# A change to a kernel

A Trainium2 kernel in raw Bass. Each change is traced through the code before it is run; then its result is given, and at the end why.

## The inputs

From the reference program:

~~~python
D_MODEL = 1024
BATCH = 1
SEQ = 512
DEPTH = 1
N_META = 16
BLOCK = 128
PAD = BLOCK - N_META
HEAD_DIM = 64
N_HEADS_A = 8
N_KV_A = 2
GROUP_A = N_HEADS_A // N_KV_A
WINDOW = 128
N_HEADS_B = 8
T5_BUCKETS = 32
T5_MAX_DIST = 128
PEER_HEADS = 8
PEER_NKEYS = 128
PEER_EXPERTS = PEER_NKEYS * PEER_NKEYS
PEER_DQ = 256
PEER_TOPK = 16
PEER_CHUNK = 128
LN_EPS = 1e-5
NEG = -1e30
DEEPNORM_ALPHA = (2 * DEPTH) ** 0.25
DEEPNORM_BETA = (8 * DEPTH) ** -0.25
FORGET_BIAS = 3.0
W_QA = N_HEADS_A * HEAD_DIM
W_KA = N_KV_A * HEAD_DIM
W_B = N_HEADS_B * HEAD_DIM
IN_SIZES = (W_QA, W_KA, W_KA, W_B, W_B, W_B, N_HEADS_B, D_MODEL, D_MODEL)
IN_VALUE_COLS = (False, False, True, False, False, True, False, False, False)
IN_COLS = W_QA + 2 * W_KA + 3 * W_B + N_HEADS_B + 2 * D_MODEL
kernel_name = 'hybrid_swa_fox_peer_block'
_drawn_inputs = setup_inputs
def setup_inputs(seed: int = 0) -> dict:
    key = jax.random.key(seed)
    ks = jax.random.split(key, 24)
    f32 = jnp.float32
    D = D_MODEL
    beta = DEEPNORM_BETA
    nrm = lambda k, shape, s: jax.random.normal(k, shape, f32) * s
    x = nrm(ks[0], (BATCH, SEQ, D), 1.0)
    meta_tokens = nrm(ks[1], (N_META, D), 1.0)
    emb_ln_g = 1.0 + nrm(ks[2], (D,), 0.02)
    emb_ln_b = nrm(ks[3], (D,), 0.02)
    rel_bias = nrm(ks[4], (T5_BUCKETS, N_HEADS_A), 0.5)
    in_keys = jax.random.split(ks[5], len(IN_SIZES))
    w_in = jnp.concatenate(
        [nrm(kk, (DEPTH, D, n), D ** -0.5 * (beta if isv else 1.0))
         for kk, n, isv in zip(in_keys, IN_SIZES, IN_VALUE_COLS)], axis=-1)
    b_in = nrm(ks[6], (DEPTH, IN_COLS), 0.02)
    f0 = W_QA + 2 * W_KA + 3 * W_B
    b_in = b_in.at[:, f0:f0 + N_HEADS_B].add(FORGET_BIAS)
    attn_sinks = nrm(ks[7], (DEPTH, N_HEADS_A), 0.5)
    w_pa = nrm(ks[8], (DEPTH, W_QA, D), W_QA ** -0.5 * beta)
    w_pb = nrm(ks[9], (DEPTH, W_B, D), W_B ** -0.5 * beta)
    w_o = nrm(ks[10], (DEPTH, D, D), D ** -0.5 * beta)
    ln1_g = 1.0 + nrm(ks[11], (DEPTH, D), 0.02)
    ln1_b = nrm(ks[12], (DEPTH, D), 0.02)
    peer_wq = nrm(ks[13], (DEPTH, D, PEER_HEADS * PEER_DQ), D ** -0.5)
    peer_subkeys = nrm(ks[14], (DEPTH, PEER_HEADS, 2, PEER_NKEYS, PEER_DQ // 2), (PEER_DQ // 2) ** -0.5)
    peer_u = nrm(ks[15], (DEPTH, PEER_EXPERTS, D), D ** -0.5 * beta)
    peer_v = nrm(ks[16], (DEPTH, PEER_EXPERTS, D), beta)
    ln2_g = 1.0 + nrm(ks[17], (DEPTH, D), 0.02)
    ln2_b = nrm(ks[18], (DEPTH, D), 0.02)
    return {'x': x, 'meta_tokens': meta_tokens, 'emb_ln_g': emb_ln_g, 'emb_ln_b': emb_ln_b,
            'rel_bias': rel_bias, 'w_in': w_in, 'b_in': b_in, 'attn_sinks': attn_sinks,
            'w_pa': w_pa, 'w_pb': w_pb, 'w_o': w_o, 'ln1_g': ln1_g, 'ln1_b': ln1_b,
            'peer_wq': peer_wq, 'peer_subkeys': peer_subkeys, 'peer_u': peer_u, 'peer_v': peer_v,
            'ln2_g': ln2_g, 'ln2_b': ln2_b}
def setup_inputs(seed=0):
    import zlib
    import numpy as np
    out = dict(_drawn_inputs(seed))
    spreads = {}
    factors = {'meta_tokens': 21.143,
     'rel_bias': 3.852,
     'attn_sinks': 64.0,
     'ln2_g': 8.243,
     'ln2_b': 8.334}
    for name, (base, spread) in spreads.items():
        noise = np.random.default_rng([zlib.crc32(name.encode()), seed]).standard_normal(out[name].shape)
        drawn = base * np.exp(spread * noise) if base else spread * noise
        out[name] = __import__('jax').numpy.asarray(drawn.astype(out[name].dtype))
    for name, factor in factors.items():
        out[name] = (out[name] * factor).astype(out[name].dtype)
    return out
~~~

## The kernel

This version passes the check below. Parts that the changes do not touch are left out, as marked.

~~~python
from contextlib import ExitStack
import numpy as np
import concourse.bass as bass
from concourse import mybir
P = 128
D = 1024
SEQ = 512
META = 16
COLS = SEQ + META
HALF = COLS // 2
KT = D // P
NBLK = SEQ // P
HEADS = 8
HD = 64
NKEYS = 128
TOPK = 16
BUCKETS = 32
EPS = 1e-5
ALPHA = 2.0 ** 0.25
NEG = -1e30
LOWEST = -3.0e38
GATE_SCALE = 2.0 ** 15
RING = 4
N_PROJ = 19
N_MERGE = 24
N_OUT = 8
N_PQ = 16
FIRST_MERGE = N_PROJ
N_GATE = 2 * (KT - 1)
FIRST_MIX = FIRST_MERGE + N_GATE
FIRST_OUT = FIRST_MERGE + N_MERGE
FIRST_PQ = FIRST_OUT + N_OUT
FIRST_U = FIRST_PQ + N_PQ
FIRST_V = FIRST_U + NKEYS
UNITS = 2 * NBLK * HEADS
EXTRA = 16
PARTS = P // EXTRA
DENSE = SEQ - P - EXTRA
LAST = FIRST_V + NKEYS
PADDED = 64
CHUNK = 8
BATCHES = DENSE // CHUNK
STORED = 16
STORES = DENSE // STORED
VGROUP = 8
GATHERS = 7
SLOTS = HEADS * TOPK
MORE = SLOTS // PARTS
COLUMNS = SLOTS + MORE
NEAR, FAR_COLS = 4, 4
CANDS = NEAR * TOPK + (TOPK - NEAR) * FAR_COLS
DECODE = [4, 16, 48, 84]
TURN = [None, 21, 57, 93]
BATCH_AT = [23 + 2 * b for b in range(16)] + [59 + 2 * b for b in range(16)] + [95 + b for b in range(14)]
LOW_BY_ACT = 32
SEARCHES = sorted([(FIRST_PQ + 4 + 2 * h, FIRST_PQ + 5 + 2 * h, 0, h) for h in range(HEADS)] +
# ... lines 57 to 59 left out
UNIT_FIRST = [first for first, _, _, _ in SEARCHES]
UNIT_SECOND = [second for _, second, _, _ in SEARCHES]
DOT, AXPY = 0, 1
HALF_SLOTS = SLOTS // 2
ITEMS = ([(DOT, j) for j in range(HALF_SLOTS)] +
# ... lines 65 to 69 left out
DOTS_DONE = [max(i + 1 for i, it in enumerate(ITEMS) if it == (DOT, j)) for j in range(COLUMNS)]
COEF = 16
# ... lines 72 to 102 left out
AHEAD = 3
ITEMS_AT = [0]
# ... lines 105 to 110 left out
ALU = mybir.AluOpType
ACT = mybir.ActivationFunctionType
AX = mybir.AxisListType
C_ID, C_MASK, C_IOTA, C_IOTA16, C_EPS, C_ONE, C_SUM = 0, 128, 256, 384, 400, 401, 402
C_COLS = 402 + EXTRA
class Chain:
    def __init__(self, eng, sem):
        self.eng, self.sem, self.n, self.past = eng, sem, 0, 0
    def mark(self, ins):
        ins.then_inc(self.sem, 1)
        self.n += 1
    def settle(self):
        self.eng.wait_ge(self.sem, self.n + self.past)
    def settle_apart(self, memset, spare):
        self.settle()
        memset(spare, 0.0)
    def link(self, ins):
        self.mark(ins)
        self.settle()
    def loop(self, i, each):
        self.start, self.each, self.past = self.n, each, i * each
    def end(self, times):
        assert self.n - self.start == self.each, (self.n - self.start, self.each)
        self.n = self.start + self.each * times
        self.past = 0
def unit_of(u):
    window = u < UNITS // 2
    n, h = (u % (UNITS // 2)) // HEADS, u % HEADS
    tile, half = (h % 4, h // 4) if window else (h // 2, h % 2)
    return window, n, h, tile, half
def pieces_of(u):
    window, n, _, _, _ = unit_of(u)
    if window:
        return [(0, META, None), (META, P, 0)] if n == 0 else [(0, P, n - 1), (P, P, n)]
    return [(0, META, None)] + [(META + P * b, P, b) for b in range(n + 1)]
def width_of(u):
    c, k, _ = pieces_of(u)[-1]
    return c + k
PAIRED = UNITS // 2
STEPS = [(u, u + 1) for u in range(0, PAIRED, 2)] + [(u,) for u in range(PAIRED, UNITS)]
N_STEPS = len(STEPS)
def placed(s):
    return [(u, i * width_of(u)) for i, u in enumerate(STEPS[s])]
def pieces_at(s):
    return [(u, first + c, keys, b) for u, first in placed(s) for c, keys, b in pieces_of(u)]
def has_meta(s):
    return sum(b is None for _, _, _, b in pieces_at(s))
TILES = [4] * 16 + [2] * 16 + [3, 3, 2, 2, 2, 2, 2, 0] + [0] * 8
def tiles_before(s):
    return sum(TILES[:s])
def slab_ended(s):
    done, before = tiles_before(s + 1) // KT, tiles_before(s) // KT
    return done - 1 if 0 <= s < N_STEPS and done > before else None
def block_ended(s):
    return STEPS[s][-1] // HEADS if 0 <= s < N_STEPS and STEPS[s][-1] % HEADS == HEADS - 1 else None
def build(nc, x, meta, consts, buckets, outside, norm_cols, b_cols, rel_bias, sinks, w_proj, w_merge, w_out,
          w_pq, subkeys, u_exp, v_exp, u_rows, norm_rows, out):
    ctx = ExitStack()
    with ctx:
        def sem(name):
            return ctx.enter_context(nc.semaphore(name))
        def place(stack, **specs):
            return [stack.enter_context(nc.sbuf_tensor(n, s, t)) for n, (s, t) in specs.items()]
# ... lines 174 to 177 left out
        hT_hi, hT_lo = place(ctx, hT_hi=([P, KT, COLS], F32R), hT_lo=([P, KT, COLS], F32R))
        ident = cst[:, C_ID:C_ID + P]
# ... lines 180 to 252 left out
        psS = ctx.enter_context(nc.psum_tensor("psS", [P, 2, 2 * SEQ], F32))
        psT = ctx.enter_context(nc.psum_tensor("psT", [P, 2 * SEQ], F32))
        psO = ctx.enter_context(nc.psum_tensor("psO", [P, 2, SEQ], F32))
        banks = [psS[:, 0, 0:SEQ], psS[:, 0, SEQ:], psS[:, 1, 0:SEQ], psS[:, 1, SEQ:],
                 psT[:, 0:SEQ], psT[:, SEQ:], psO[:, 0, :], psO[:, 1, :]]
        def out_bank(m):
            return (m + 4) % KT
        wide = [psS[:, 0, :], psS[:, 1, :], psT[:, :], psO[:, :, :].rearrange("p o q -> p (o q)")]
        w_dram = nc.dram_tensor("w_dram", [P, HEADS, 3 * P], F32).ap()
        c_dram = nc.dram_tensor("c_dram", [HEADS, COLS], F32).ap()
        sc_dram = nc.dram_tensor("sc_dram", [NBLK, P, 2 * HEADS * NKEYS], F32).ap()
        gelu_dram = nc.dram_tensor("gelu_dram", [NKEYS, P, DENSE], F32).ap()
        gates_dram = nc.dram_tensor("gates_dram", [NKEYS // VGROUP, P, STORES, VGROUP * STORED], F32).ap()
        idx_dram = nc.dram_tensor("idx_dram", [EXTRA, SLOTS], U32).ap()
        g_dram = nc.dram_tensor("g_dram", [EXTRA, SLOTS], F32).ap()
        v_rows = v_exp.rearrange("b a d -> (b a) d")
        cst_in, bias_in, x_in, keys_in = sem("cst_in"), sem("bias_in"), [sem(f"x_in{t}") for t in range(5)], sem("keys_in")
        landed = [sem(f"landed{r}") for r in range(RING)]
        hi_done, lo_done, slab_used = sem("hi_done"), sem("lo_done"), sem("slab_used")
        std_done, norm_done, turned, xT_done, hT_hi_done, hT_lo_done = (
            sem("std_done"), sem("norm_done"), sem("turned"), sem("xT_done"), sem("hT_hi_done"), sem("hT_lo_done"))
        evacuated = sem("evacuated")
        z_done, soft_done, c_done, c_out, ck_in, c_turned = (
            sem("z_done"), sem("soft_done"), sem("c_done"), sem("c_out"), sem("ck_in"), sem("c_turned"))
        w_mm, w_done, w_stored, biasA_in = sem("w_mm"), sem("w_done"), sem("w_stored"), sem("biasA_in")
# ... lines 278 to 307 left out
        act_step, dve_step = sem("act_step"), sem("dve_step")
        block = ctx.enter_context(nc.Block())
        def staging(q):
            return (q + STORES) % 2
        stores_of = [sum(staging(q) == r for q in range(STORES)) for r in range(2)]
        def slab_source(n):
            if n < FIRST_MERGE:
                return w_proj[n]
            if n < FIRST_OUT:
                return w_merge[n - FIRST_MERGE]
            if n < FIRST_PQ:
                return w_out[n - FIRST_OUT]
            if n < FIRST_U:
                return w_pq[n - FIRST_PQ]
            if n < FIRST_V:
                return u_exp[n - FIRST_U]
            return v_exp[n - FIRST_V]
        def load(sp, n):
            if n >= RING:
                sp.wait_ge(lo_done, n - RING + 1)
            sp.dma_start(raw[:, n % RING, :], slab_source(n)).then_inc(landed[n % RING], 16)
        def split_hi(act, n):
            act.wait_ge(landed[n % RING], 16 * (n // RING + 1))
            if n >= RING:
                act.wait_ge(slab_used, n - RING + 1)
            nc.scalar.activation(hi[:, n % RING, :], raw[:, n % RING, :], ACT.Copy).then_inc(hi_done, 1)
        def split_lo(dve, n):
            dve.wait_ge(hi_done, n + 1)
            nc.vector.tensor_tensor(lo[:, n % RING, :], raw[:, n % RING, :], hi[:, n % RING, :].bitcast(F32),
                                    ALU.subtract).then_inc(lo_done, 1)
        def pq_bank(q):
            return banks[(0, 2, 6, 7)[q]] if q < 4 else banks[2 * (q % 2)]
        def split_product(out_ap, w_h, w_l, x_h, x_l, start, stop):
            nc.tensor.matmul(out_ap, w_h, x_l, start=start, stop=False)
            nc.tensor.matmul(out_ap, w_l, x_h, start=False, stop=False)
            return nc.tensor.matmul(out_ap, w_h, x_h, start=False, stop=stop)
        def slab_parts(slot, k):
            return hi[:, slot, k * P:(k + 1) * P], lo[:, slot, k * P:(k + 1) * P]
        def gate_input(v):
            half = N_GATE // 2
            return early_gates[:, v, :] if v < half else late_gates[:, v - half, :]
        def exp_count(s):
            return sum(2 if unit_of(u)[0] else 1 for step in STEPS[:s + 1] for u in step)
        def meta_count(s):
            return sum(has_meta(t) > 0 for t in range(s + 1))
# ... lines 353 to 431 left out
        def _(act):
# ... lines 433 to 520 left out
            for k in range(KT):
                act.wait_ge(unit_done, k + 1)
                gain, shift = ncol[:, 2 * KT + k:2 * KT + k + 1], ncol[:, 3 * KT + k:3 * KT + k + 1]
                nc.scalar.activation(hT_hi[:, k, 0:SEQ], unit_h[:, k % 2, :], ACT.Identity, scale=gain,
                                     bias=shift).then_inc(hT_hi_done, 1)
                nc.scalar.activation(acc[:, k, :], unit_h[:, k % 2, :], ACT.Identity, scale=gain,
                                     bias=shift).then_inc(h_done, 1)
            act.wait_ge(keys_in, 16)
            nc.scalar.activation(sk_hi[:, :, :], sk_raw[:, :, :], ACT.Copy).then_inc(sk_hi_done, 1)
            for q in range(N_PQ + 1):
                if q < N_PQ:
                    n = FIRST_PQ + q
                    split_hi(act, n + AHEAD)
                    act.wait_ge(slab_used, n + 1)
                    if q >= 2:
                        act.wait_ge(sc_mm, q - 1)
                    nc.scalar.activation(pq_hi[:, q % 2, :], pq_bank(q), ACT.Copy).then_inc(pq_hi_done, 1)
                if q >= 1:
                    act.wait_ge(sc_mm, q)
                    if q >= 3:
                        act.wait_ge(sc_out[(q - 1) % 2], 16 * ((q - 1) // 2))
                    nc.scalar.activation(sc[:, (q - 1) % 2, :], banks[4 + (q - 1) % 4], ACT.Copy).then_inc(sc_done, 1)
            def gate_exp(t):
                act.wait_ge(less_done, t + 1)
                nc.scalar.activation(best[:, t % 2, :], best[:, t % 2, :], ACT.Exp).then_inc(g_exp_done, 1)
            def rows_of_first_block():
                act.wait_ge(row_turned, 1)
                nc.scalar.activation(h_row[:, :], wide[2], ACT.Copy)
                nc.scalar.activation(h_more, wide[3].rearrange("p (k d) -> p k d", k=KT), ACT.Copy)
                nc.scalar.activation(y_row[:, :], wide[2], ACT.Copy, scale=ALPHA).then_inc(row_done, 1)
            def evacuate_batch(b):
                act.wait_ge(G_mm, b + 1)
                chunk, part = b // (STORED // CHUNK), b % (STORED // CHUNK)
                if part == 0 and chunk >= 2:
                    act.wait_ge(first_out[staging(chunk)], 16 * (chunk // 2))
                    act.wait_ge(gates_out[staging(chunk)], 16 * (chunk // 2))
                nc.scalar.activation(gates[:, staging(chunk), :, part * CHUNK:(part + 1) * CHUNK],
                                     wide[2 + b % 2].rearrange("p (c b) -> p b c", c=CHUNK), ACT.Copy,
                                     scale=1.0 / GATE_SCALE).then_inc(G_act, 1)
            def store_chunk(q):
                act.wait_ge(G_act, (q + 1) * (STORED // CHUNK))
                r = staging(q)
                for groups, sent in ((slice(0, 2), first_out), (slice(2, NKEYS // VGROUP), gates_out)):
                    act.dma_start(gates_dram[groups, :, q, :].rearrange("g a k -> a g k"),
                                  gates[:, r, groups.start * VGROUP:groups.stop * VGROUP, :].rearrange(
                                      "a (g b) t -> a g (b t)", b=VGROUP)).then_inc(sent[r], 16)
            def hot_low_parts(b):
                r, at = b % 2, b * CHUNK % P
                act.wait_ge(hotAB_done, b + 1)
                for c in range(CHUNK):
                    last = nc.scalar.activation(hotG_lo[:, r, c // 2, :, c % 2], hotAB[:, r, CHUNK // 2 + c // 2, :, c % 2],
                                                ACT.Copy,
                                                scale=gT_lo[:, at + c:at + c + 1])
                last.then_inc(hot_lo_done, 1)
            def store_last_block():
                act.wait_ge(g_done, NBLK - 1)
                act.dma_start(idx_dram, idx_last[P - EXTRA:P, :]).then_inc(more_out, 16)
                act.dma_start(g_dram, best[P - EXTRA:P, (NBLK - 1) % 2, :]).then_inc(more_out, 16)
            def load_more():
                act.wait_ge(more_out, 32)
                act.dma_start(idx[:, SLOTS:COLUMNS], idx_dram.rearrange("t (s c) -> (t s) c", s=PARTS)).then_inc(
                    more_idx_in, 16)
                act.dma_start(g_row[:, SLOTS:COLUMNS], g_dram.rearrange("t (s c) -> (t s) c", s=PARTS)).then_inc(
                    more_g_in, 16)
            def gelu_of_dots(c):
                act.wait_ge(item_done, DOTS_DONE[COEF * (c + 1) - 1])
                cols = slice(COEF * c, COEF * (c + 1))
                nc.scalar.activation(coef[:, cols], dots[:, cols], ACT.Gelu).then_inc(coef_done, 1)
            def norm_of_row_std(cols):
                nc.scalar.activation(rs2[:, 0, cols], mv2[:, cols, 1], ACT.Sqrt, bias=eps).then_inc(std2_done, 1)
            split_hi(act, FIRST_U + AHEAD)
            act.wait_ge(h_done, KT)
# ... lines 593 to 596 left out
            for s in range(2 * NKEYS):
                v = s - NKEYS
                if v + AHEAD >= 0 and v + AHEAD < NKEYS:
                    w = v + AHEAD
                    act.wait_ge(act_done, w + 1)
                    if w >= RING:
                        act.wait_ge(slab_used, FIRST_V + w - RING + 1)
                    nc.scalar.activation(act_hi[:, w % RING, :], act_t[:, w % RING, :], ACT.Copy).then_inc(ahi_done, 1)
                if s < NKEYS:
                    act.wait_ge(slab_used, FIRST_U + s + 1)
                    if s >= RING:
                        act.wait_ge(gelu_out[s % RING], 16 * (s // RING))
                    nc.scalar.activation(gelu[:, s % RING, :], banks[s % RING][:, 0:DENSE], ACT.Gelu).then_inc(gelu_done, 1)
                if s + RING < 2 * NKEYS:
                    split_hi(act, FIRST_U + s + RING)
# ... lines 612 to 618 left out
                if s in TURN:
                    act.wait_ge(idx_turned, TURN.index(s))
                    nc.scalar.activation(gT_hi[:, :], banks[5][:, 0:P], ACT.Copy, scale=GATE_SCALE).then_inc(gT_hi_done, 1)
                if (stored_chunks + 1) * (STORED // CHUNK) <= evacuated_batches:
                    store_chunk(stored_chunks)
# ... lines 624 to 641 left out
        def _(dve):
            own = Chain(dve, dve_step)
            V = nc.vector
            def newton(y, var, t1):
                own.link(V.tensor_tensor(t1, y, y, ALU.mult))
                own.link(V.scalar_tensor_tensor(t1, var, EPS, t1, ALU.add, ALU.mult))
                own.link(V.tensor_scalar(t1, t1, -0.5, 1.5, ALU.mult, ALU.add))
                own.link(V.tensor_tensor(y, y, t1, ALU.mult))
            own.link(V.memset(mv[:, :, :], 1.0))
            for t in range(NBLK + 1):
                rows = P if t < NBLK else META
                dve.wait_ge(x_in[t], 16)
                for c in range(2):
                    own.mark(V.bn_stats(stats[0:rows, t, 6 * c:6 * c + 6], xin[0:rows, t, c * 512:(c + 1) * 512]))
                own.settle()
                own.mark(V.bn_aggr(mv[0:rows, t, :], stats[0:rows, t, :]))
            own.settle()
            own.link(V.tensor_copy(rs[:, 1, :], mv[:, :, 1]))
            dve.wait_ge(cst_in, 48)
            V.tensor_copy(rs[:, 2, :], mv[:, :, 0]).then_inc(norm_done, 1)
            dve.wait_ge(std_done, 1)
            own.link(V.reciprocal(rs[:, 3, :], rs[:, 0, :]))
            newton(rs[:, 3, :], rs[:, 1, :], rs[:, 2, :])
            for t in range(NBLK + 1):
                rows = P if t < NBLK else META
                V.tensor_scalar(xin[0:rows, t, :], xin[0:rows, t, :], mv[0:rows, t, 0:1], rs[0:rows, 3, t:t + 1],
                                ALU.subtract, ALU.mult).then_inc(norm_done, 1)
            for k in range(KT):
                dve.wait_ge(xT_done, k + 1)
                dve.wait_ge(hT_hi_done, k + 1)
                V.tensor_tensor(hT_lo[:, k, :], xT[:, k % 2, :], hT_hi[:, k, :].bitcast(F32),
                                ALU.subtract).then_inc(hT_lo_done, 1)
                if k < AHEAD:
                    split_lo(dve, k)
            V.memset(ones[:, :], 1.0).then_inc(ones_set, 1)
            dve.wait_ge(bias_in, 64)
            dve.wait_ge(w_mm, 1)
            V.tensor_tensor(wrow[:, 0, :], psO[0:HEADS, 0, 0:3 * P], wrow[:, 1, :], ALU.add).then_inc(w_done, 1)
            own.link(V.tensor_scalar(snk[:, 1, :], snk[:, 0, :], -1.0, None, ALU.mult))
            for n in range(N_PROJ):
                split_lo(dve, n + AHEAD)
                dve.wait_ge(slab_used, n + 1)
                bias = bcol[:, n:n + 1]
                def halves(v):
                    return v.rearrange("p (b c) -> p b c", b=2)
                ps = halves(psS[:, n % 2, :])[:, :, 0:HALF]
                if n == 0:
                    V.tensor_scalar(halves(logf[:, 0, :]), ps[0:HEADS], bias[0:HEADS, :], None, ALU.add).then_inc(z_done, 1)
                    dve.wait_ge(z_done, 1)
                    V.tensor_scalar(logf[:, 4, :], logf[:, 0, :], 0.0, None, ALU.min).then_inc(evacuated, 1)
                    continue
                if 1 <= n <= 4 or 7 <= n <= 10:
                    dst = (qaT[:, n - 1, :] if n <= 4 else qbT[:, n - 7, :])
                    V.tensor_scalar(dst, psS[:, n % 2, 0:SEQ], bias, HD ** -0.5, ALU.add, ALU.mult).then_inc(evacuated, 1)
                else:
                    dst = kaT[:, :] if n == 5 else vT[:, 0, :] if n == 6 else (
                        kbT[:, n - 11, :] if n <= 14 else vT[:, n - 14, :])
                    if n == 5 or 11 <= n <= 14:
                        V.tensor_scalar(dst[:, 0:META], ps[:, 1, HALF - META:], bias, None, ALU.add)
                        V.tensor_scalar(dst[:, META:META + HALF], ps[:, 0, :], bias, None, ALU.add)
                        V.tensor_scalar(dst[:, META + HALF:], ps[:, 1, 0:HALF - META], bias, None,
                                        ALU.add).then_inc(evacuated, 1)
                    else:
                        V.tensor_scalar(halves(dst), ps, bias, None, ALU.add).then_inc(evacuated, 1)
                if n == 3:
                    dve.wait_ge(soft_done, 1)
                    own.mark(V.memset(logf[:, 1, :], 1.0))
                    own.link(V.tensor_tensor(logf[:, 4, :], logf[:, 4, :], logf[:, 3, :], ALU.subtract))
                    own.link(V.tensor_tensor_scan(logf[:, 5, SEQ:COLS], logf[:, 1, SEQ:COLS], logf[:, 4, SEQ:COLS],
                                                  0.0, ALU.mult, ALU.add))
                    V.tensor_tensor_scan(logf[:, 5, 0:SEQ], logf[:, 1, 0:SEQ], logf[:, 4, 0:SEQ],
                                         logf[:, 5, COLS - 1:COLS], ALU.mult, ALU.add).then_inc(c_done, 1)
                if n == 8:
                    dve.wait_ge(c_turned, 1)
                    own.link(V.tensor_copy(cq[:, :, :].rearrange("p n h -> p (n h)"), psO[:, 1, 0:NBLK * HEADS]))
            dve.wait_ge(biasA_in, 16)
            dve.wait_ge(ck_in, 16)
            for s in range(N_STEPS + 4):
                last_step = 1 <= s <= N_STEPS
                if last_step:
                    u0, u1 = STEPS[s - 1][0], STEPS[s - 1][-1] + 1
                def sum_done():
                    if last_step:
                        dve.wait_ge(exp_done, exp_count(s - 1))
                        if unit_of(u0)[0]:
                            r0 = rsum[:, 0, u0:u1]
                            own.mark(V.tensor_tensor(r0, r0, sexp[:, u0:u1], ALU.add))
                def invert_sum():
                    if last_step:
                        own.mark(V.reciprocal(rsum[:, 1, u0:u1], rsum[:, 0, u0:u1]))
                if s < N_STEPS:
                    u, count = STEPS[s][0], len(STEPS[s])
                    window, n, h, tile, half = unit_of(u)
                    L = width_of(u)
                    S = psS[:, s % 2, 0:count * L].rearrange("p (g k) -> p g k", g=count)
                    dve.wait_ge(s_mm, s + 1)
                    if window:
# ... lines 739 to 746 left out
                    else:
# ... lines 748 to 755 left out
                        own.settle()
                        V.tensor_reduce(nmax[:, u:u + count], S, AX.X, ALU.max, negate=True).then_inc(nmax_done, 1)
                else:
                    sum_done()
# ... lines 760 to 771 left out
                if w is not None:
                    dve.wait_ge(o_hi_done, w + 1)
                    cols = slice((w % NBLK) * P, (w % NBLK + 1) * P)
                    V.tensor_tensor(oT_lo[:, w // NBLK, :, cols], psO[:, w % 2, :].rearrange("p (t q) -> p t q", t=4),
                                    oT_hi[:, w // NBLK, :, cols].bitcast(F32), ALU.subtract).then_inc(o_lo_done, 1)
            for m in range(KT):
                last = FIRST_MIX + m if m < KT - 1 else FIRST_OUT - 1
                for n in range(FIRST_MIX + m, last + 1):
                    split_lo(dve, n + AHEAD)
                dve.wait_ge(slab_used, last + 1)
                dve.wait_ge(gate_done, 2 * m + 2)
                if m >= 2:
# ... lines 784 to 786 left out
                own.settle()
                V.tensor_tensor(mix[:, m % 2, 0, :], mix[:, m % 2, 0, :], mix[:, m % 2, 1, :], ALU.add).then_inc(mix_done, 1)
                dve.wait_ge(m_hi_done, m + 1)
                V.tensor_tensor(m_lo[:, m, :], mix[:, m % 2, 0, :], m_hi[:, m, :].bitcast(F32),
                                ALU.subtract).then_inc(m_lo_done, 1)
            def half_stats(c):
                dve.wait_ge(r_turned, c + 1)
                for t in range(NBLK):
                    ins = V.bn_stats(stats1[:, t, 6 * c:6 * c + 6], banks[4 + t])
                    if t < NBLK - 1:
                        own.mark(ins)
                ins.then_inc(r_stats_done, 1)
                dve.wait_ge(r_stats_done, c + 1)
            for m in range(KT):
                split_lo(dve, FIRST_OUT + m + AHEAD)
                own.link(V.tensor_tensor(acc[:, m, :], hT_hi[:, m, 0:SEQ].bitcast(F32), hT_lo[:, m, 0:SEQ].bitcast(F32),
                                         ALU.add))
                dve.wait_ge(slab_used, FIRST_OUT + m + 1)
                V.scalar_tensor_tensor(acc[:, m, :], acc[:, m, :], ALPHA, psS[:, m % 2, 0:SEQ],
                                       ALU.mult, ALU.add).then_inc(r_done, 1)
                if m == KT // 2 + 1:
                    half_stats(0)
# ... lines 809 to 816 left out
            newton(rs1[:, 3, :], rs1[:, 1, :], rs1[:, 2, :])
            V.scalar_tensor_tensor(rs1[:, 4, :], mv1[:, :, 0], -1.0, rs1[:, 3, :], ALU.mult, ALU.mult).then_inc(rs1_done, 1)
            for t in range(NBLK):
                V.tensor_scalar(diag[:, t, :], ident, rs1[:, 3, t:t + 1], None, ALU.mult).then_inc(diag_done, 1)
            dve.wait_ge(spread_done, 2)
            for k in range(KT + 1):
                if k < KT:
                    own.link(V.tensor_tensor(acc[:, k, :], acc[:, k, :], banks[1], ALU.mult))
                    if k >= 2:
                        dve.wait_ge(h_done, k - 1)
                    V.tensor_tensor(unit_h[:, k % 2, :], acc[:, k, :], banks[3], ALU.add).then_inc(unit_done, 1)
                if k >= 1:
                    dve.wait_ge(h_done, k)
                    V.tensor_tensor(hT_lo[:, k - 1, 0:SEQ], acc[:, k - 1, :], hT_hi[:, k - 1, 0:SEQ].bitcast(F32),
                                    ALU.subtract).then_inc(hT_lo_done, 1)
            dve.wait_ge(sk_hi_done, 1)
            V.tensor_tensor(sk_lo[:, :, :], sk_raw[:, :, :], sk_hi[:, :, :].bitcast(F32), ALU.subtract).then_inc(sk_done, 1)
# ... lines 834 to 878 left out
            def heads_of(v):
                return v.rearrange("p (u k) -> p u k", k=TOPK)
# ... lines 881 to 938 left out
            def turned_keys(t):
                dve.wait_ge(idx_turned, t)
                if t > 1:
                    dve.wait_ge(hot_lo_done, (t - 1) * (P // CHUNK))
                own.mark(V.tensor_copy(iabT[:, :, 0, :], banks[4][:, 0:P].rearrange("p (b c) -> p b c", c=CHUNK)))
                own.mark(V.tensor_copy(iabT[:, :, 1, :], banks[4][:, P:2 * P].rearrange("p (b c) -> p b c", c=CHUNK)))
                dve.wait_ge(gT_hi_done, t)
                own.mark(V.scalar_tensor_tensor(gT_lo[:, :], banks[5][:, 0:P], GATE_SCALE, gT_hi[:, :],
                                                ALU.mult, ALU.subtract))
                own.settle()
# ... lines 949 to 953 left out
                def spread(v):
                    return v.rearrange("p (q c) -> p q c", c=2).unsqueeze(2).to_broadcast([P, v.shape[1] // 2, NKEYS, 2])
# ... lines 956 to 965 left out
            def weights_of_dots(c):
                dve.wait_ge(coef_done, c + 1)
                if COEF * c == SLOTS:
                    dve.wait_ge(more_g_in, 16)
                cols = slice(COEF * c, COEF * (c + 1))
                own.mark(V.tensor_tensor(coef[:, cols], coef[:, cols], g_row[:, cols], ALU.mult))
            def item(i):
# ... lines 973 to 985 left out
                if j == SLOTS:
                    V.tensor_scalar(y_more[:, :], row, coef[:, j:j + 1], None, ALU.mult).then_inc(item_done, 1)
                    return
                total = y_row if j < SLOTS else y_more
                if j > 0:
                    dve.wait_ge(item_done, max(a + 1 for a, it in enumerate(ITEMS) if it == (AXPY, j - 1)))
                V.scalar_tensor_tensor(total[:, :], row, coef[:, j:j + 1], total[:, :],
                                       ALU.mult, ALU.add).then_inc(item_done, 1)
            def at_position(n):
                for k in range(NBLK * HEADS):
                    if UNIT_FIRST[k] == n:
                        top_first(k)
                    if UNIT_SECOND[k] == n:
                        top_second(k)
# ... lines 1000 to 1012 left out
            for s in range(2 * NKEYS):
# ... lines 1014 to 1016 left out
                if 0 <= v + AHEAD < NKEYS:
# ... lines 1018 to 1029 left out
                    V.tensor_tensor(act_t[:, w % RING, :].rearrange("p (q t) -> p q t", t=STORED),
                                    gel_in[:, w % RING, :].rearrange("p (q t) -> p q t", t=STORED),
                                    gate_in[g % 2][:, :, at:at + STORED], ALU.mult).then_inc(act_done, 1)
                if 0 <= v + 2 < NKEYS:
                    w = v + 2
                    dve.wait_ge(ahi_done, w + 1)
                    if w >= RING:
                        dve.wait_ge(slab_used, FIRST_V + w - RING + 1)
                    V.tensor_tensor(act_lo[:, w % RING, :], act_t[:, w % RING, :], act_hi[:, w % RING, :].bitcast(F32),
                                    ALU.subtract).then_inc(alo_done, 1)
# ... lines 1040 to 1056 left out
            def row_stats(t, source):
                for c in range(2):
                    own.mark(V.bn_stats(stats2[:, t, 6 * c:6 * c + 6], source[:, c * 512:(c + 1) * 512]))
                own.settle()
                own.mark(V.bn_aggr(mv2[:, t, :], stats2[:, t, :]))
            def row_var(cols):
                own.settle()
                V.tensor_copy(rs2[:, 1, cols], mv2[:, cols, 1]).then_inc(var2_done, 1)
            def row_gain(t, source):
                own.mark(V.scalar_tensor_tensor(tok[:, t, :], source, mv2[:, t, 0:1], gain_shift[:, 0, :],
                                                ALU.subtract, ALU.mult))
            def row_rs(cols, count):
                dve.wait_ge(var2_done, count)
                dve.wait_ge(std2_done, count)
                own.link(V.reciprocal(rs2[:, 3, cols], rs2[:, 0, cols]))
                newton(rs2[:, 3, cols], rs2[:, 1, cols], rs2[:, 2, cols])
            def row_shift(t):
                V.scalar_tensor_tensor(tok[:, t, :], tok[:, t, :], rs2[:, 3, t:t + 1], gain_shift[:, 1, :],
                                       ALU.mult, ALU.add).then_inc(tok_done, 1)
            dve.wait_ge(item_done, len(ITEMS))
            row_stats(0, y_row)
# ... lines 1078 to 1082 left out
            for m in range(KT):
                dve.wait_ge(v_mm, m + 1)
                V.scalar_tensor_tensor(acc[:, m, P:], acc[:, m, P:], ALPHA, banks[out_bank(m)][:, 0:SEQ - P],
                                       ALU.mult, ALU.add).then_inc(y_added, 1)
            for t in range(1, NBLK):
                dve.wait_ge(out_turned, t)
                row_stats(t, wide[(t + 1) % NBLK])
            row_var(slice(1, NBLK))
            for t in range(1, NBLK):
                row_gain(t, wide[(t + 1) % NBLK])
            row_rs(slice(1, NBLK), 2)
            for t in range(1, NBLK):
                row_shift(t)
        @block.tensor
        def _(pe):
            mm, turn = nc.tensor.matmul, nc.tensor.transpose
            def slab(n, slot, out_ap, x_h, x_l, ks, ends=(True, True)):
                for a, (k, kx) in enumerate(ks):
                    wh, wl = slab_parts(slot, k)
                    last = split_product(out_ap, wh, wl, x_h(kx), x_l(kx), ends[0] and a == 0,
                                         ends[1] and a == len(ks) - 1)
                return last
            def tokens(k):
                return hT_hi[:, k, 0:SEQ]
            def tokens_lo(k):
                return hT_lo[:, k, 0:SEQ]
            all_k = [(k, k) for k in range(KT)]
            pe.wait_ge(cst_in, 48)
            pe.wait_ge(norm_done, NBLK + 2)
            for k in range(KT):
                if k >= 2:
                    pe.wait_ge(xT_done, k - 1)
                for t in range(NBLK):
                    turn(psS[:, k % 2, t * P:(t + 1) * P], xin[:, t, k * P:(k + 1) * P], ident)
                turn(psS[:, k % 2, SEQ:COLS], xin[0:META, NBLK, k * P:(k + 1) * P],
                     ident[0:META, 0:META]).then_inc(turned, 1)
            pe.wait_ge(bias_in, 64)
            mm(psO[0:HEADS, 0, 0:3 * P], relb[:, :], buck[:, :], start=True, stop=True).then_inc(w_mm, 1)
            pe.wait_ge(xT_done, KT)
            for n in range(N_PROJ):
                pe.wait_ge(lo_done, n + 1)
                if n >= 2:
                    pe.wait_ge(evacuated, n - 1)
                if 1 <= n <= 4 or 7 <= n <= 10:
                    last = slab(n, n % RING, psS[:, n % 2, 0:SEQ], tokens, tokens_lo, all_k)
                else:
                    for b in range(2):
                        half = slice(b * HALF, (b + 1) * HALF)
                        if n == 0 and b == 0:
                            for k in range(KT):
                                pe.wait_ge(hT_lo_done, k + 1)
                                slab(n, 0, psS[:, 0, 0:HALF], lambda k: hT_hi[:, k, half], lambda k: hT_lo[:, k, half],
                                     [(k, k)], ends=(k == 0, k == KT - 1))
                            continue
                        last = slab(n, n % RING, psS[:, n % 2, b * SEQ:b * SEQ + HALF], lambda k: hT_hi[:, k, half],
                                    lambda k: hT_lo[:, k, half], all_k)
                last.then_inc(slab_used, 1)
                if n == 6:
                    pe.wait_ge(c_done, 1)
                    for b in range(NBLK):
                        last = turn(psO[:, 1, b * HEADS:(b + 1) * HEADS], logf[:, 5, b * P:(b + 1) * P],
                                    ident[0:HEADS, 0:HEADS])
                    last.then_inc(c_turned, 1)
            pe.wait_ge(evacuated, N_PROJ)
            for b in range(NBLK + 1):
                if 2 <= b < NBLK:
                    pe.wait_ge(v_ready, b - 1)
                for f in range(5):
                    if b < NBLK:
                        last = turn(psS[:, b % 2, f * P:(f + 1) * P], vT[:, f, b * P:(b + 1) * P], ident)
                    else:
                        last = turn(psT[0:META, f * P:(f + 1) * P], vT[:, f, SEQ:COLS], ident)
                last.then_inc(v_turned, 1)
            pe.wait_ge(v_ready, NBLK + 1)
            def key_runs(u):
                runs = []
                for c, width, b in pieces_of(u):
                    k = 0 if b is None else META + b * P
                    if runs and runs[-1][2] == k:
                        runs[-1] = (*runs[-1][:2], k + width)
                    else:
                        runs.append((c, k, k + width))
                c, k0, k1 = runs[-1]
                if c + k1 - k0 > SEQ:
                    runs[-1:] = [(c, k0, k0 + SEQ - c), (SEQ, k0 + SEQ - c, k1)]
                return runs
            for s in range(-1, N_STEPS + 2):
# ... lines 1170 to 1183 left out
                for done in range(tiles_before(max(s, 0)), tiles_before(s + 1)):
                    v, k = done // KT, done % KT
                    if k == 0:
                        pe.wait_ge(lo_done, FIRST_MERGE + v + 1)
                        if v >= 2:
                            pe.wait_ge(gate_in_done, v - 1)
                    last = slab(FIRST_MERGE + v, (FIRST_MERGE + v) % RING, psS[:, v % 2, SEQ:], tokens, tokens_lo,
                                [(k, k)], ends=(k == 0, k == KT - 1))
                    if k == KT - 1:
                        last.then_inc(slab_used, 1)
                if 1 <= s <= N_STEPS:
                    pe.wait_ge(p_done, s)
# ... lines 1196 to 1231 left out
            for m in range(KT):
                for j in (range(3) if m == KT - 1 else (2,)):
                    n = FIRST_MIX + m + (j if m == KT - 1 else 0)
                    pe.wait_ge(lo_done, n + 1)
                    if j < 2:
                        last = slab(n, n % RING, psS[:, m % 2, j * SEQ:(j + 1) * SEQ], tokens, tokens_lo, all_k)
                    else:
                        if m >= 2:
                            pe.wait_ge(mix_done, m - 1)
                        for e in range(2):
                            last = slab(n, n % RING, banks[4 + 2 * (m % 2) + e], lambda k: oT_hi[:, e, k, :],
                                        lambda k: oT_lo[:, e, k, :], [(4 * e + k, k) for k in range(4)])
                    last.then_inc(slab_used, 1)
            pe.wait_ge(ones_set, 1)
            def turn_sum(k):
                pe.wait_ge(r_done, k + 1)
                if k == KT // 2:
                    pe.wait_ge(r_stats_done, 1)
                for t in range(NBLK):
                    at = k % (KT // 2) * P
                    last = turn(banks[4 + t][:, at:at + P], acc[:, k, t * P:(t + 1) * P], ident)
                if k % (KT // 2) == KT // 2 - 1:
                    last.then_inc(r_turned, 1)
            pe.wait_ge(gate_done, 2 * KT)
            for m in range(N_OUT):
                n = FIRST_OUT + m
                pe.wait_ge(lo_done, n + 1)
                pe.wait_ge(m_lo_done, KT)
                if m >= 2:
                    pe.wait_ge(r_done, m - 1)
                slab(n, n % RING, psS[:, m % 2, 0:SEQ], lambda k: m_hi[:, k, :], lambda k: m_lo[:, k, :],
                     all_k).then_inc(slab_used, 1)
                if m >= 1:
                    turn_sum(m - 1)
# ... lines 1266 to 1272 left out
            for q in range(3):
                pe.wait_ge(lo_done, FIRST_PQ + q + 1)
            for k in range(KT):
                pe.wait_ge(hT_lo_done, KT + k + 1)
                for q in range(3):
                    n = FIRST_PQ + q
# ... lines 1279 to 1298 left out
            def dense(k):
                return hT_hi[:, k, P:P + DENSE]
            def dense_lo(k):
                return hT_lo[:, k, P:P + DENSE]
            def gate_matrices(b):
                r = b % 2
                pe.wait_ge(hot_done, b + 1)
                pe.wait_ge(hot_lo_done, b + 1)
                if b >= 2:
                    pe.wait_ge(G_act, b - 1)
                for c in range(CHUNK):
                    dst = banks[4 + 2 * r + c // 4][:, (c % 4) * P:(c % 4 + 1) * P]
                    q, s = c // 2, c % 2
                    mm(dst, hotAB[:, r, q, :, s], hotG_hi[:, r, q, :, s], start=True, stop=False)
                    last = mm(dst, hotAB[:, r, q, :, s], hotG_lo[:, r, q, :, s], start=False, stop=True)
                last.then_inc(G_mm, 1)
            def turn_keys(t):
                pe.wait_ge(g_done, t)
                pe.wait_ge(row_done, 1)
                if t > 1:
                    pe.wait_ge(G_act, (t - 1) * (P // CHUNK))
                turn(banks[4][:, 0:P], keys[:, 0, :], ident)
                turn(banks[4][:, P:2 * P], keys[:, 1, :], ident)
                turn(banks[5][:, 0:P], best[:, t % 2, :], ident).then_inc(idx_turned, 1)
# ... lines 1323 to 1389 left out
def tiles(w):
    k, f = w.shape
    return w.reshape(k // P, P, f // P, P).transpose(2, 1, 0, 3)
def kernel(x, meta_tokens, emb_ln_g, emb_ln_b, rel_bias, w_in, b_in, attn_sinks, w_pa, w_pb, w_o,
# ... lines 1394 to 1414 left out
    bias = a["b_in"][0]
# ... lines 1416 to 1431 left out
    for name, v in ins.items():
        v = np.ascontiguousarray(v)
        arrays[f"in_{name}"] = v
        args.append(nc.dram_tensor(f"in_{name}", v.shape, mybir.dt.from_np(v.dtype), kind="ExternalInput").ap())
    out = nc.dram_tensor("out_0", (SEQ, D), F32, kind="ExternalOutput").ap()
# ... lines 1437 to 1440 left out
~~~

## The check

Each version is built for the chip and then run in the instruction-level simulator with its race detector on. The run must end, and the outputs must be finite and agree with the reference within bounds. A version can fail by a data race, a semaphore race, a deadlock, NaN or inf, wrong values, a read of memory that it has not written, or a refusal by the build. The simulator fills memory that was never written with NaN and refuses most reads of bytes that still belong to an earlier tile.

## Change 1, to the kernel above

~~~diff
--- before.py
+++ after.py
@@ -22,6 +22,7 @@
 GATE_SCALE = 2.0 ** 15
 RING = 4
 N_PROJ = 19
+N_EARLY = 3
 N_MERGE = 24
 N_OUT = 8
 N_PQ = 16
@@ -666,25 +667,23 @@
                 rows = P if t < NBLK else META
                 V.tensor_scalar(xin[0:rows, t, :], xin[0:rows, t, :], mv[0:rows, t, 0:1], rs[0:rows, 3, t:t + 1],
                                 ALU.subtract, ALU.mult).then_inc(norm_done, 1)
+            for n in range(N_EARLY):
+                split_lo(dve, n)
             for k in range(KT):
                 dve.wait_ge(xT_done, k + 1)
                 dve.wait_ge(hT_hi_done, k + 1)
                 V.tensor_tensor(hT_lo[:, k, :], xT[:, k % 2, :], hT_hi[:, k, :].bitcast(F32),
                                 ALU.subtract).then_inc(hT_lo_done, 1)
-                if k < AHEAD:
-                    split_lo(dve, k)
             V.memset(ones[:, :], 1.0).then_inc(ones_set, 1)
-            dve.wait_ge(bias_in, 64)
-            dve.wait_ge(w_mm, 1)
-            V.tensor_tensor(wrow[:, 0, :], psO[0:HEADS, 0, 0:3 * P], wrow[:, 1, :], ALU.add).then_inc(w_done, 1)
-            own.link(V.tensor_scalar(snk[:, 1, :], snk[:, 0, :], -1.0, None, ALU.mult))
             for n in range(N_PROJ):
                 split_lo(dve, n + AHEAD)
                 dve.wait_ge(slab_used, n + 1)
                 bias = bcol[:, n:n + 1]
                 def halves(v):
                     return v.rearrange("p (b c) -> p b c", b=2)
-                ps = halves(psS[:, n % 2, :])[:, :, 0:HALF]
+                whole = psT[:, :] if n == 0 else psS[:, n % 2, :]
+                square = banks[5 + n] if 1 <= n < N_EARLY else psS[:, n % 2, 0:SEQ]
+                ps = halves(whole)[:, :, 0:HALF]
                 if n == 0:
                     V.tensor_scalar(halves(logf[:, 0, :]), ps[0:HEADS], bias[0:HEADS, :], None, ALU.add).then_inc(z_done, 1)
                     dve.wait_ge(z_done, 1)
@@ -692,7 +691,7 @@
                     continue
                 if 1 <= n <= 4 or 7 <= n <= 10:
                     dst = (qaT[:, n - 1, :] if n <= 4 else qbT[:, n - 7, :])
-                    V.tensor_scalar(dst, psS[:, n % 2, 0:SEQ], bias, HD ** -0.5, ALU.add, ALU.mult).then_inc(evacuated, 1)
+                    V.tensor_scalar(dst, square, bias, HD ** -0.5, ALU.add, ALU.mult).then_inc(evacuated, 1)
                 else:
                     dst = kaT[:, :] if n == 5 else vT[:, 0, :] if n == 6 else (
                         kbT[:, n - 11, :] if n <= 14 else vT[:, n - 14, :])
@@ -711,6 +710,11 @@
                                                   0.0, ALU.mult, ALU.add))
                     V.tensor_tensor_scan(logf[:, 5, 0:SEQ], logf[:, 1, 0:SEQ], logf[:, 4, 0:SEQ],
                                          logf[:, 5, COLS - 1:COLS], ALU.mult, ALU.add).then_inc(c_done, 1)
+                if n == N_EARLY + 2:
+                    dve.wait_ge(bias_in, 64)
+                    dve.wait_ge(w_mm, 1)
+                    V.tensor_tensor(wrow[:, 0, :], psO[0:HEADS, 0, 0:3 * P], wrow[:, 1, :], ALU.add).then_inc(w_done, 1)
+                    own.link(V.tensor_scalar(snk[:, 1, :], snk[:, 0, :], -1.0, None, ALU.mult))
                 if n == 8:
                     dve.wait_ge(c_turned, 1)
                     own.link(V.tensor_copy(cq[:, :, :].rearrange("p n h -> p (n h)"), psO[:, 1, 0:NBLK * HEADS]))
@@ -1108,32 +1112,44 @@
                 return hT_lo[:, k, 0:SEQ]
             all_k = [(k, k) for k in range(KT)]
             pe.wait_ge(cst_in, 48)
-            pe.wait_ge(norm_done, NBLK + 2)
-            for k in range(KT):
-                if k >= 2:
-                    pe.wait_ge(xT_done, k - 1)
-                for t in range(NBLK):
-                    turn(psS[:, k % 2, t * P:(t + 1) * P], xin[:, t, k * P:(k + 1) * P], ident)
-                turn(psS[:, k % 2, SEQ:COLS], xin[0:META, NBLK, k * P:(k + 1) * P],
-                     ident[0:META, 0:META]).then_inc(turned, 1)
-            pe.wait_ge(bias_in, 64)
-            mm(psO[0:HEADS, 0, 0:3 * P], relb[:, :], buck[:, :], start=True, stop=True).then_inc(w_mm, 1)
+            for k in range(KT + 1):
+                if k < KT:
+                    if k >= 2:
+                        pe.wait_ge(xT_done, k - 1)
+                    for t in range(NBLK):
+                        if k == 0:
+                            pe.wait_ge(norm_done, t + 2)
+                        turn(psS[:, k % 2, t * P:(t + 1) * P], xin[:, t, k * P:(k + 1) * P], ident)
+                    if k == 0:
+                        pe.wait_ge(norm_done, NBLK + 2)
+                    turn(psS[:, k % 2, SEQ:COLS], xin[0:META, NBLK, k * P:(k + 1) * P],
+                         ident[0:META, 0:META]).then_inc(turned, 1)
+                if k >= 1:
+                    j = k - 1
+                    if j == 0:
+                        pe.wait_ge(lo_done, N_EARLY)
+                    pe.wait_ge(hT_lo_done, k)
+                    for n in range(N_EARLY):
+                        halves = [slice(0, HALF), slice(HALF, COLS)] if n == 0 else [slice(0, SEQ)]
+                        for b, cols in enumerate(halves):
+                            out_ap = banks[4 + b][:, 0:HALF] if n == 0 else banks[5 + n]
+                            last = slab(n, n, out_ap, lambda k: hT_hi[:, k, cols], lambda k: hT_lo[:, k, cols],
+                                        [(j, j)], ends=(j == 0, j == KT - 1))
+                        if j == KT - 1:
+                            last.then_inc(slab_used, 1)
             pe.wait_ge(xT_done, KT)
-            for n in range(N_PROJ):
+            for n in range(N_EARLY, N_PROJ):
                 pe.wait_ge(lo_done, n + 1)
-                if n >= 2:
+                if n >= N_EARLY + 2:
                     pe.wait_ge(evacuated, n - 1)
+                if n == N_EARLY + 2:
+                    pe.wait_ge(bias_in, 64)
+                    mm(psO[0:HEADS, 0, 0:3 * P], relb[:, :], buck[:, :], start=True, stop=True).then_inc(w_mm, 1)
                 if 1 <= n <= 4 or 7 <= n <= 10:
                     last = slab(n, n % RING, psS[:, n % 2, 0:SEQ], tokens, tokens_lo, all_k)
                 else:
                     for b in range(2):
                         half = slice(b * HALF, (b + 1) * HALF)
-                        if n == 0 and b == 0:
-                            for k in range(KT):
-                                pe.wait_ge(hT_lo_done, k + 1)
-                                slab(n, 0, psS[:, 0, 0:HALF], lambda k: hT_hi[:, k, half], lambda k: hT_lo[:, k, half],
-                                     [(k, k)], ends=(k == 0, k == KT - 1))
-                            continue
                         last = slab(n, n % RING, psS[:, n % 2, b * SEQ:b * SEQ + HALF], lambda k: hT_hi[:, k, half],
                                     lambda k: hT_lo[:, k, half], all_k)
                 last.then_inc(slab_used, 1)
~~~

### Trace

1. The hunks, in order.
- Constants: adds `N_EARLY = 3`.
- DVE start: `split_lo` 0..2 moves from inside the hT loop to before it. The `bias_in`/`w_mm` waits, the `wrow` add and the `snk` negate leave this place.
- DVE projection loop: new views `whole` (psT for n=0) and `square` (banks[6], banks[7] for n=1,2).
- DVE: the square evacuation reads `square`.
- DVE: the `wrow`/`snk` block is put back after n=5's evacuation.
- PE: transposes interleave with contraction step j=k-1 of slabs 0..2. The norm waits become per tile. The projection loop starts at 3, its `evacuated` wait starts at n=5, and the `w_mm` matmul sits at n=5.

2. `N_EARLY = 3` equals `AHEAD = 3` and is below `RING = 4`, so `slab(n, n, ...)` names slots 0, 1, 2, the same as n % RING.

3. Is a tile transposed before it is normalised? DVE puts one `norm_done` on `rs[:, 2, :]` and one on each `xin` tile, so tile t is ready at t+2. PE at k=0 waits 2, 3, 4, 5 for t=0..3, then `NBLK + 2` = 6 for the META rows. From k=1 on, all six are already in. All increments come from DVE in its own order, and VectorE is strict FIFO. The per-tile waits match.

4. PSUM regions of the early groups. n=0 uses banks[4][:, 0:264] and banks[5][:, 0:264]; `HALF` is 264, within 512 fp32. n=1 uses `banks[5 + 1]`, which is psO 0, and n=2 uses banks[7], which is psO 1. Transposes use psS, banks 0..3. Four accumulation groups stay open across j=0..7, and the Trainium skill's PSUM page says a `first_mm` clears the whole 2 KiB bank in the quadrants written. Each group owns a different bank, and the transposes touch none of them, so no group's bits are cleared by another.

5. Flags by trip. j=0: `ends=(True, False)`, so `start` is set on the first of three products only. j=3: both are False. j=7: `stop` is set on the last product. `x_h(kx)` gets kx=j and the weights get k=j. The lambdas capture `cols` but are called inside that same trip, so late binding does no harm. The lambda's `k` is a parameter and leaves the loop's k alone.

6. Operands of the early products. PE at k=1 waits `lo_done >= 3` and `hT_lo_done >= 1`. DVE waited `hT_hi_done, k + 1` before each `hT_lo`, so hT_hi[:, j] is covered as well. Middle, k=4: transpose 4 needs `xT_done >= 3`, then `hT_lo_done >= 4` covers j=3. Last, k=8: no transpose, `hT_lo_done >= 8`, j=7. Lo slices 0..2 were written behind `hi_done` 1..3. All operands are written before they are read.

7. Can the handshake close into a cycle? PE needs lo_done 3 before it transposes k=2. DVE needs hi_done 3 before it makes any `hT_lo`. Both depend on ACT reaching `split_hi` 0, 1, 2 without needing turned 3 or hT_lo_done 1. If ACT does these at its start, or while the norm runs, they need only `landed`, and nothing closes. If ACT interleaves `split_hi(k)` after evacuation k, then `split_hi(2)` would sit behind transpose 2 and a cycle would exist. The ACT start, within lines 433 to 520, is left out, so the order there is open. The printed lines show no cycle.

8. DVE n=0..2. At n=0: `split_lo(3)` needs hi_done 4, a slot with no earlier slab. `slab_used >= 1` arrives at j=7. `halves(psT[:, :])[:, :, 0:264]` reads the two bank ranges PE wrote; psT has 1024 columns, so each half is one bank. At n=1 and n=2, `square` is [P, 512] in banks 6 and 7, fully written, with fp32 PSUM reads into SBUF. For n=3, `square` falls back to psS[:, 1, 0:SEQ], where PE put slab 3. n=7..10 do likewise, since `1 <= n < N_EARLY` is false. One PSUM tensor input each is legal for VectorE.

9. psS reuse with fewer waits. PE n=3 writes psS 1 and n=4 writes psS 0 with no `evacuated` wait. Their last contents were transposes 7 and 6, released by `xT_done, KT` just before. n=0..2 no longer use psS. n=5 waits evacuated 4, so n=3 is out of psS 1. n=6 waits evacuated 5, so n=4 is out of psS 0. The last, n=18, waits 17. The counts hold because DVE still increments once for every n from 0.

10. The relative-bias matmul now lands in psO 0 after slab 1 lived there. At PE n=5, `evacuated >= 4` covers n=1 (count 2). DVE reads it after n=5's evacuation behind `w_mm >= 1`. PE issues `w_mm` before slab 5, and DVE needs slab_used 6 first, so there is no mutual wait. PE is then on slab 6 in psS 0, a different bank. The later psO 0 users follow `evacuated, N_PROJ`, and its later increments come after the wrow read in DVE order.

11. `c_turned` writes psO 1 at n=6, where slab 2 was. n=5's wait of 4 covers evacuated 3. `c_done` is issued by DVE after n=3, behind slab_used 4, which PE reached earlier.

12. Which waits went with the removed block? DVE's `bias_in` wait used to stand before the first `bcol` read, and now n=0..5 read `bcol` without it. Is `bcol` on that semaphore? The loads are left out. Besides `meta` and `norm_rows`, the build takes seven small inputs: consts, buckets, outside, norm_cols, b_cols, rel_bias, sinks. `bias_in` at 64 is four DMAs and `cst_in` at 48 is three. PE needs bias_in for `relb` and `buck`, and DVE's moved block needs it for `wrow[:, 1]` and `snk`, which makes four. That puts `bcol` under `cst_in`, which DVE waits for before `rs[:, 2, :]`. This is an inference from counts, but it uses up both numbers exactly.

13. The moved `w_done`. Its consumer stores to w_dram and later signals `biasA_in`, and that wait on DVE is still after the projection loop. If the queue that waits for `w_done` also loads slabs 4..8 afterwards, the later signal could block it: DVE n=5 needs `split_lo(8)`. Those lines are left out, so no cycle is shown. `c_done` already has a similar late signal from DVE, after n=3, so a consumer of late projection results is nothing new. `own.link` on `snk` runs in Chain order and stays ahead of the attention steps.

14. Slab ring after the early phase. `slab_used` 1, 2, 3 fire at j=7 in order n=0, 1, 2. `split_hi(4)` needs slab_used 1, and PE n=3 needs only lo_done 4, from slot 3, so the ring advances. At n=4, lo_done 5 needs DVE `split_lo(4)`, issued at DVE n=1 after the n=0 evacuation. That needs slab_used 1 and the z_done self-wait, both available.

15. Weighing. Bank ownership, flags, semaphore counts and psS reuse all close on printed lines. The riskiest new access is the bias matmul into psO 0 over slab 1's sums, closed by `pe.wait_ge(evacuated, n - 1)` at n=5. What remains is a possible deadlock in unseen ACT or DMA order (steps 7 and 13), and less so the semaphore of `bcol`. No printed line supports a failure, so the forecast is a pass.

Verdict before the run: it passes the check (chance of passing: 74 in 100).

### Result

The version failed with a data race.

~~~text
RaceCondition: Single-core race (core 0)
READ(logf) without proper synchronization with prior op WRITE(logf) which is DVE instruction #43, but this READ is only synchronized with DVE instructions through #42.
Prior Instruction I-5691 : DVE TensorScalarPtr wait:S[z_done]>=1 out=[dt.float32@logf_set+2112:[[3168, 8], [1, 528]]] in=[dt.float32@logf_set:[[3168, 8], [1, 528]], 0] op0=AluOpType.min reverse0=False op1=AluOpType.bypass reverse1=False apply_transpose=False is_tensor_scalar_addr=False is_scalar_tensor_tensor=False is_tensor_tensor_scan=False negate_second_output=False  update:S[evacuated]++1
Current Instruction I-5706 : DVE TensorTensor out=[dt.float32@logf_set+2112:[[3168, 8], [1, 528]]] in=[dt.float32@logf_set+2112:[[3168, 8], [1, 528]], dt.float32@logf_set+1584:[[3168, 8], [1, 528]]] op=AluOpType.subtract  update:S[dve_step]++1
~~~

## Trying a fix

The subtract at n=3 (I-5706) reads `logf[:, 4, :]`, written by the min at n=0 (I-5691, DVE #43), whose only increment is `evacuated`. The message says the read is synchronized only through #42, likely the write that raises `z_done`; `soft_done` likely stems from that. Before the change, PE waited for `evacuated` 1 at n=2 and 2 at n=3, so DVE's `slab_used` 4 carried the min's completion. With `N_EARLY`, PE's first such wait is at n=5, so `slab_used` 4 carries none. DVE program order alone does not supply it. The repair needs a wait covering the min before the subtract. `evacuated` stands at 4 there, after the increments for n=0..3, so waiting for 4 counts them all and leaves PE's early slabs free.

~~~diff
--- before.py
+++ after.py
@@ -705,4 +705,5 @@
                 if n == 3:
                     dve.wait_ge(soft_done, 1)
+                    dve.wait_ge(evacuated, n + 1)
                     own.mark(V.memset(logf[:, 1, :], 1.0))
                     own.link(V.tensor_tensor(logf[:, 4, :], logf[:, 4, :], logf[:, 3, :], ALU.subtract))
~~~

The wait for `evacuated` 4 includes the min's own increment, so the subtract sees its finished write. All four increments precede the wait in DVE order and need nothing after it, so no cycle is added. The later scans already follow `own.link`. Left over are the unseen placement of the `w_done` consumer, which might block slab loads, and the load semaphore of `bcol`. Neither has appeared in a message, so a pass is more likely than not. Chance of passing: 80 in 100.

The patched version passed the check.

The run confirms the cure and that neither `w_done` nor `bcol` fails the check; the patched version was not run on a chip. The wait asks more than needed: count 1 covers the min, while 4 also holds the memset and the subtract until the n = 3 evacuation has finished. The change stays whole. That #42 raises `z_done` follows from the printed lines: it is the DVE instruction just before the min, which is #43, and DVE itself waits for `z_done` between the two. That `soft_done` stems from it rests on left-out lines.

## Why change 1 failed

The deciding rule behind the message: a read of what the same engine wrote needs a wait that covers the write, or an explicit drain after it. The `own` chain did not count the min, and before the change only the detour through PE's `evacuated` waits protected the row.

The Trainium skill's VectorE page agrees that the DRAIN is no fence, but it also measured that one intervening DVE op removes the stale read. The evacuations of n = 1, 2 and 3 and more stand between, so a chip would by that measurement read correctly (not run).

The trace in hindsight. Step 9 went wrong by being too narrow. It saw that n = 3 and n = 4 run "with no `evacuated` wait" and tested only whether the psS banks were free. It assumed the wait protected nothing else. Step 12 asked which waits left with a removed block, but only for the DVE block, never for PE's `if n >= 2`.

Step 8 took up DVE n = 0 and stopped at the PSUM reads. Steps 11 and 13 named the `c_done` that the `if n == 3:` block issues, but no step checked what that block reads, though its lines and the min's are printed.

Step 12's assignment of `bcol` to `cst_in` was a count, not a proof. The deadlock worries of steps 7 and 13 are not borne out by the patched version, which keeps that order. Step 15's claim that no printed line supports a failure is false.

To carry over. When a change drops or delays a cross-engine wait, list every earlier instruction whose completion that wait passed on, including the engine's own SBUF writes that it reads back later, and not only the PSUM bank the wait seems to guard.
